# A change to a kernel

A Trainium2 kernel in raw Bass. Each change is traced through the code before it is run; then its result is given, and at the end why.

## The inputs

From the reference program:

~~~python
D_MODEL = 1024
BATCH = 1
SEQ = 256
DEPTH = 2
N_HEADS = 16
HEAD_DIM = D_MODEL // N_HEADS
N_MIXERS = 2
GRID_W = 64
NA_ROWS = 8
NA_COLS = 16
DIL_GROUPS = ((128, 1), (512, 4), (2048, 16))
N_GROUPS = len(DIL_GROUPS)
BAND_BLOCK = 128
D_FF = -(-8 * D_MODEL // (3 * 256)) * 256
RMS_EPS = 1e-6
NEG_INF = -1e30
N_A_LAYERS = (DEPTH + 1) // 2
N_B_LAYERS = DEPTH // 2
MEM_LEN = 256
EPS = 1e-6
N_NORMS = 8
D_FF_2 = 2816
RW_HEADS = 8
RW_HEAD_DIM = 64
RW_WIDTH = RW_HEADS * RW_HEAD_DIM
RW_DECAY_RANK = 64
RW_AAA_RANK = 64
RW_GATE_RANK = 128
RW_LN_EPS = 64e-5
RW_SIZES = (RW_WIDTH, RW_WIDTH, RW_WIDTH, RW_DECAY_RANK, RW_AAA_RANK, RW_GATE_RANK)
RW_IN = 3 * RW_WIDTH + RW_DECAY_RANK + RW_AAA_RANK + RW_GATE_RANK
RT_HEADS = 4
RT_KEY_DIM = 128
RT_VAL_DIM = 128
RT_WIDTH = RT_HEADS * RT_VAL_DIM
RT_CHUNK = 128
RT_ROPE_BASE = 10000.0
RT_SIZES = (RT_HEADS * RT_KEY_DIM, RT_HEADS * RT_KEY_DIM, RT_WIDTH, RT_WIDTH)
RT_IN = 2 * RT_HEADS * RT_KEY_DIM + 2 * RT_WIDTH
def setup_inputs(seed=0):
    out = dict(first_inputs(seed))
    for name, value in second_inputs(seed + 1).items():
        if name != "x":
            out[name + "_2"] = value
    return out
def setup_inputs(seed=0):
    import zlib
    import numpy as np
    out = dict(_drawn_inputs(seed))
    spreads = {}
    factors = {'mem_norm_g_2': 3.376,
     'rw_w2_2': 3.726,
     'rw_a0_2': 3.626,
     'rw_k_k_2': 2.827,
     'rw_ln_g_2': 6.831,
     'rw_ln_b_2': 6.542,
     'rt_gn_g_2': 6.495,
     'rt_gn_b_2': 6.355,
     'dsa_q_norm_g_2': 6.546,
     'dsa_kv_norm_g_2': 8.0,
     'sc_conv_b_2': 55.553}
    for name, (base, spread) in spreads.items():
        noise = np.random.default_rng([zlib.crc32(name.encode()), seed]).standard_normal(out[name].shape)
        drawn = base * np.exp(spread * noise) if base else spread * noise
        out[name] = __import__('jax').numpy.asarray(drawn.astype(out[name].dtype))
    for name, factor in factors.items():
        out[name] = (out[name] * factor).astype(out[name].dtype)
    return out
~~~

## The kernel

This version passes the check below. Parts that the changes do not touch are left out, as marked.

~~~python
from contextlib import ExitStack
import numpy as np
import concourse.bass as bass
from concourse import mybir
P = 128
D = 1024
T = 256
KT = D // P
FF = 2816
FT = FF // P
CHUNK = 2048
HEADS, HD = 16, 64
# ... lines 13 to 18 left out
AXX = mybir.AxisListType.X
STAGES = (
    ("na", 0), ("ffn", 0), ("dil", 0), ("ffn", 1),
    ("ffn", 2), ("rwrt", 0), ("xa", 0), ("ffn", 3),
    ("ffn", 4), ("dsa", 0), ("xa", 1), ("ffn", 5),
# ... lines 24 to 34 left out
CONSTS = [("ident", 128), ("ones", 128), ("blk", 128), ("swap", 128), ("slopes", 16), ("na_mask", 64),
# ... lines 36 to 42 left out
PAIRED = ("ffn", "xa", "dsa", "rwrt")
# ... lines 44 to 50 left out
    two = lambda a: a.reshape(2, P, 512).transpose(1, 0, 2).reshape(P, 1024)
# ... lines 52 to 55 left out
def proj_chunks(kind):
    return {"na": 12, "ffn": FT, "dil": 36, "rwrt": 15, "xa": 6, "dsa": 9}[kind]
def out_tiles(kind):
    return {"na": 8, "ffn": FT, "dil": 8, "rwrt": 8, "xa": 4, "dsa": 8}[kind]
def n_chunks(stages):
    return sum(proj_chunks(k) + out_tiles(k) // 2 for k, _ in stages)
def build_program(nc, stages, wstream, xin, memin, vecs_d, consts_d, rpb, small, out):
    NCH = n_chunks(stages)
    with ExitStack() as ctx:
        def sb(name, shape, dt=F32):
            return ctx.enter_context(nc.sbuf_tensor(name, shape, dt))
        sems = {}
        def sem(name):
            if name not in sems:
# ... lines 70 to 77 stand in the diff
            for n, by in adds.items():
                base[tag, n] = (f"{group}_{n}", count.get((group, n), 0))
                count[group, n] = base[tag, n][1] + by
        for s_, (kind_, _) in enumerate(stages):
            shares(f"s{s_}pre", "pre", {**NORM, "x": KT if s_ else 0})
            shares(f"s{s_}", "ffn" if kind_ == "ffn" else "attn", ADDS[kind_])
            if kind_ == "xa":
                shares(f"s{s_}m", "mem", {**NORM, "n": KT, "ld": 16})
            shares(f"s{s_}post", "post", {"sq": KT, "st": 1, "mv": 1, "rs": 1, "bc": 1, "rb": 1, "ob": 3})
        shares("end", "pre", {"x": KT})
        def sg(tag, n):
            return sem(base[tag, n][0] if (tag, n) in base else f"{tag}_{n}")
        def at(tag, n, value):
            return sg(tag, n), value + (base[tag, n][1] if (tag, n) in base else 0)
# ... lines 92 to 104 left out
        sm = sb("sm", [P, 16])
        Sb = sb("Sb", [P, 2, 512])
        PTb = sb("PTb", [P, 2, 512])
        ar_at = -(-nc.sbuf_base // 64) * 64
        AR = nc.alloc_sbuf_tensor_at("AR", [P, 2 * FT, T], F32R, offset=ar_at)
# ... lines 110 to 114 left out
        slopes = cst[:, 384:400]
        acc = [ctx.enter_context(nc.psum_tensor(f"acc{i}", [P, 512], F32)) for i in range(4)]
# ... lines 117 to 142 left out
        pj_free = sem("pj_free")
# ... lines 144 to 149 left out
        def chunk_loop(eng, w, n, body, peel=0, is_proj=False, last=False):
            g0, p0 = w.g, w.p
            for c in range(peel):
                body(c, g0 + c, (g0 + c) % 3, (g0 + c) // 3, p0 + c, (p0 + c) % 3)
            rest = n - peel
            q = max(0, (rest - 3) // 3) if last else rest // 3
            c0 = peel
            if q > 1:
                with eng.Fori(0, q) as i:
                    for j in range(3):
                        s = c0 + j
                        body(i * 3 + s, i * 3 + (g0 + s), (g0 + s) % 3, i + (g0 + s) // 3,
                             i * 3 + (p0 + s), (p0 + s) % 3)
                c0 += 3 * q
            for c in range(c0, n):
                body(c, g0 + c, (g0 + c) % 3, (g0 + c) // 3, p0 + c, (p0 + c) % 3)
# ... lines 166 to 168 left out
        def mm3(o, slot, b, k_hi, k_lo, first, last, inc=None):
            wh = whi[:, slot, b * P:(b + 1) * P]
            wl = wlo[:, slot, b * P:(b + 1) * P]
            nc.tensor.matmul(o, wh, k_hi, start=first, stop=False, skip_group_check=True)
            nc.tensor.matmul(o, wh, k_lo, start=False, stop=False, skip_group_check=True)
            return nc.tensor.matmul(o, wl, k_hi, start=False, stop=last, skip_group_check=True)
        def mm3t(o, wh, wl, k_hi, k_lo, first, last):
# ... lines 176 to 181 left out
        def tile_fm(bank, half, slot, hs=xh, ls=xl, off=0, lofs=0):
# ... lines 183 to 191 left out
        def pair_tm(bank, slot, hs=xh, ls=xl, off=0, lofs=0):
            for t in range(2):
                tt = slice(t * P, (t + 1) * P)
# ... lines 195 to 199 left out
        def few_tm(bank, half, slot, n):
            for t in range(2):
                tt = slice(t * P, (t + 1) * P)
# ... lines 203 to 208 left out
        def link(dve, ins):
            n_v[0] += 1
            ins.then_inc(vchain, 1)
            dve.wait_ge(vchain, n_v[0])
# ... lines 213 to 242 left out
        def stat_pe(pe, tag, k, src):
# ... lines 244 to 247 left out
            if k == KT - 1:
                x.then_inc(sg(tag, "st"), 1)
# ... lines 250 to 252 left out
        def stats_dve(dve, tag, half=1.0):
            dve.wait_ge(*at(tag, "st", 1))
            nc.vector.tensor_scalar(nt[:, 0:2], mb[:, 510:512], 1.0 / (D * half * half), EPS / (half * half),
                                    ALU.mult, ALU.add).then_inc(sg(tag, "mv"), 1)
        def stats_pool(gp, tag, rs):
            gp.wait_ge(*at(tag, "mv", 1))
            nc.gpsimd.tensor_tensor(rs, nt[:, 0:2], power[:, 0:2], ALU.pow).then_inc(sg(tag, "rs"), 1)
        def bcast_pe(pe, tag, rs):
# ... lines 261 to 264 left out
            last.then_inc(sg(tag, "bc"), 1)
        def bcast_dve(dve, tag, dst):
            dve.wait_ge(*at(tag, "bc", 1))
            nc.vector.tensor_copy(dst, mb[:, 0:T]).then_inc(sg(tag, "rb"), 1)
            dve.wait_ge(*at(tag, "rb", 1))
        def pre_act(act, tag, gain, perm):
            for k in range(KT):
# ... lines 272 to 274 left out
                nc.scalar.activation(SQ[:, k, :] if not perm else perm_view(SQ[:, k, :]),
                                     src if not perm else natural(src), ACT.Square).then_inc(sg(tag, "sq"), 1)
                nc.scalar.activation(xh[:, k, :] if not perm else perm_view(xh[:, k, :]),
                                     src if not perm else natural(src), ACT.Copy,
                                     scale=v(gain, k)).then_inc(sg(tag, "hi"), 1)
        def pre_lo(dve, tag, gain, perm, k):
# ... lines 281 to 283 left out
            nc.vector.scalar_tensor_tensor(f(xl[:, k, :]), n(xT[:, k, :]), v(gain, k), f(xh[:, k, :].bitcast(F32)),
                                           ALU.mult, ALU.subtract).then_inc(sg(tag, "lo"), 1)
# ... lines 286 to 291 left out
        def pre_pe(pe, tag):
            split_tag.append(tag)
# ... lines 294 to 297 left out
            after_chunk.append(lambda: stats_pe(pe, tag))
            after_chunk.append(lambda: bcast_pe(pe, tag, rsc[:, 2:4]))
        def post_act(act, w, tag):
            for b in range(4):
# ... lines 302 to 305 left out
                nc.scalar.activation(SQ[:, 2 * b:2 * b + 2, :].rearrange("p k t -> p (k t)"), acc[b][:, :],
                                     ACT.Square).then_inc(sg(tag, "sq"), 2)
            act_phase(act, w, 1)
        def post_dve(dve, w, tag, gain, half, nxt):
            stats_dve(dve, tag, half)
            bcast_dve(dve, tag, rB[:, :])
            for k in range(KT):
                tmp = Sb[:, k % 2, 0:T]
                link(dve, nc.vector.scalar_tensor_tensor(tmp, acc[k // 2][:, (k % 2) * T:(k % 2 + 1) * T],
                                                         v(gain, k), rB[:, :], ALU.mult, ALU.mult))
                nc.vector.tensor_tensor(xT[:, k, :], xT[:, k, :], tmp, ALU.add).then_inc(sg(nxt[0], "x"), 1)
# ... lines 317 to 322 left out
        def out_pe(pe, w, nk, lo_at, tag, ready):
            post = tag + "post"
            def last_chunk(g):
                gs, k0 = g % 3, nk - 2
                pe.wait_ge(w_lo, g + 1)
                pe.wait_ge(*at(tag, ready, nk))
                for n in range(8):
# ... lines 330 to 334 left out
                    elif n % 2:
                        x.then_inc(sg(post, "ob"), 1)
# ... lines 337 to 342 left out
            def body(c, g, gs, it, p, ps):
                if isinstance(c, int) and c == nk // 2 - 1:
# ... lines 345 to 347 left out
                for kk in range(2):
                    pe.wait_ge(*at(tag, ready, c * 2 + kk + 1))
                    for n in range(8):
                        if isinstance(c, int):
                            kt = 2 * c + kk
                            ah, al = AR[:, kt, :], AR[:, lo_at + kt, :]
                            first = kt == 0 and n % 2 == 0
                        else:
                            ah = AR[:, bass.ds(c * 2 + kk, 1), :]
                            al = AR[:, bass.ds(c * 2 + (kk + lo_at), 1), :]
                            first = False
                        x = mm3(acc[n // 2][:, (n % 2) * T:(n % 2 + 1) * T], gs, kk * 8 + n, ah, al, first, False)
                x.then_inc(w_used, 1)
            n = nk // 2
            chunk_loop(pe, w, n, body, peel=1, last=True)
        def out_act(act, w, nk):
            chunk_loop(act, w, nk // 2 - 1, lambda c, g, gs, it, p, ps: act_hi(act, g, gs, it, c), peel=1, last=True)
        def proj_pe(pe, w, n, tiles):
            def body(c, g, gs, it, p, ps):
# ... lines 367 to 369 left out
                tiles(c, (gs - w.g) % 3, pj[ps], gs).then_inc(w_used, 1)
# ... lines 371 to 373 left out
        def pair_pe(pe, w):
# ... lines 375 to 382 left out
                        last = mm3(pj[(w.p + c) % 3][:, half * T:(half + 1) * T], (w.g + c) % 3, half * KT + k,
                                   xh[:, k, :], xl[:, k, :], k == 0 and half == 0, k == KT - 1)
                    if k == KT - 1:
                        last.then_inc(w_used, 1)
            w.g += 2
            w.p += 2
            after_chunk.pop(0)()
            mid_tile.append(after_chunk.pop(0))
        def attn_pe(pe, tag, units, u0, deep=2, after=lambda i: None):
            def scores(u, U):
                if u >= 2:
                    pe.wait_ge(*at(tag, "sm", u - 1))
                if "ready" in U:
                    pe.wait_ge(pj_free, 3 + U["ready"])
                b = acc[u % 2]
                for lhsT, rhs, c0, n in U["scores"]:
                    last = nc.tensor.matmul(b[:, c0:c0 + n], lhsT, rhs, start=True, stop=True)
                last.then_inc(sg(tag, "s"), 1)
            def transposes(u, U):
                pe.wait_ge(*at(tag, "pn", u + 1))
                if u >= 2:
                    pe.wait_ge(*at(tag, "pts", u - 1))
                for j in range(U["nk"] // P):
                    last = nc.tensor.transpose(acc[2 + u % 2][:, j * P:(j + 1) * P], Sb[:, u % 2, j * P:(j + 1) * P],
                                               ident)
                last.then_inc(sg(tag, "pt"), 1)
            def values(u, U):
# ... lines 410 to 418 stand in the diff
            for i, U in enumerate(units):
                if i + 2 < len(units):
                    scores(u0 + i + 2, units[i + 2])
                transposes(u0 + i, U)
                if i:
                    values(u0 + i - 1, units[i - 1])
                after(i)
            values(u0 + len(units) - 1, units[-1])
        def attn_dve(dve, tag, units, u0, finish, after=lambda i: None, busy=()):
            def softmax_a(u, U):
# ... lines 429 to 444 stand in the diff
                if i - 1 not in busy:
                    softmax_b(u0 + i, U)
                if i + 2 < len(units):
                    softmax_a(u0 + i + 2, units[i + 2])
                if i and units[i - 1]["end"]:
                    finish(units[i - 1]["grp"])
                if i in busy and i + 1 < len(units):
                    softmax_b(u0 + i + 1, units[i + 1])
                after(i)
# ... lines 454 to 463 stand in the diff
                    act.wait_ge(*at(tag, "pv", u - 1))
                n = U["nk"]
                nc.scalar.activation(PTb[:, u % 2, 0:n], acc[2 + u % 2][:, 0:n], ACT.Copy)\
                    .then_inc(sg(tag, "pts"), 1)
            def fin(u, U):
                act.wait_ge(*at(tag, "pv", u + 1))
                finish(U["grp"])
            exps(u0, units[0])
            exps(u0 + 1, units[1])
            for i, U in enumerate(units):
                copy_pt(u0 + i, U)
                if i and units[i - 1]["end"]:
                    fin(u0 + i - 1, units[i - 1])
                if i + 2 < len(units):
                    exps(u0 + i + 2, units[i + 2])
                after(i)
            fin(u0 + len(units) - 1, units[-1])
        def o_bank(grp):
            return (mb, pj[2])[grp % 2][:, 0:T]
        def split_out(tag, perm, o_bank=o_bank):
# ... lines 484 to 487 left out
            def hi(grp):
                nc.scalar.activation(dst(AR[:, grp, :]), src(o_bank(grp)), ACT.Copy).then_inc(sg(tag, "oh"), 1)
            def lo(dve):
                def f(grp):
                    dve.wait_ge(*at(tag, "oh", grp + 1))
                    nc.vector.tensor_tensor(dst(AR[:, 8 + grp, :]), src(o_bank(grp)),
                                            dst(AR[:, grp, :].bitcast(F32)), ALU.subtract)\
                        .then_inc(sg(tag, "od"), 1)
                return f
            return hi, lo
        def ffn(tag):
# ... lines 499 to 503 left out
            def pe_f(pe, w):
# ... lines 505 to 509 left out
                proj_pe(pe, w, FT - 3, tiles)
                out_pe(pe, w, FT, FT, tag, "lo2")
            def dve_f(dve, w):
                def body(c, g, gs, it, p, ps):
                    dve.wait_ge(w_used, g + 1)
                    nc.vector.tensor_tensor(GU.rearrange("p (a t) -> p a t", a=2),
                                            pj[ps][:, :].rearrange("p (a t) -> p a t", a=2),
# ... lines 517 to 519 left out
                    dve.wait_ge(*at(tag, "th", c + 1))
                    nc.vector.scalar_tensor_tensor(A, TH, 1.0, GU[:, 0:T], ALU.add, ALU.mult)\
                        .then_inc(sg(tag, "a"), 1)
                    dve.wait_ge(*at(tag, "a", c + 1))
                    nc.vector.scalar_tensor_tensor(M, A, 0.5, GU[:, T:2 * T], ALU.mult, ALU.mult)\
                        .then_inc(sg(tag, "m"), 1)
                    dve.wait_ge(*at(tag, "hi2", c + 1))
                    nc.vector.tensor_tensor(AR[:, bass.ds(c + FT, 1), :] if not isinstance(c, int) else AR[:, c + FT, :],
                                            M, (AR[:, bass.ds(c, 1), :] if not isinstance(c, int)
                                                else AR[:, c, :]).bitcast(F32),
                                            ALU.subtract).then_inc(sg(tag, "lo2"), 1)
                chunk_loop(dve, w, FT, body, peel=2, is_proj=True)
                out_dve(dve, w, FT)
            def act_f(act, w):
                def body(c, g, gs, it, p, ps):
# ... lines 535 to 539 left out
                    nc.scalar.activation(TH, GU[:, 0:T], ACT.Tanh, scale=0.5).then_inc(sg(tag, "th"), 1)
                    act.wait_ge(*at(tag, "m", c + 1))
                    nc.scalar.activation(AR[:, bass.ds(c, 1), :] if not isinstance(c, int) else AR[:, c, :],
                                         M, ACT.Copy).then_inc(sg(tag, "hi2"), 1)
                chunk_loop(act, w, FT, body, peel=2, is_proj=True)
                out_act(act, w, FT)
            return pe_f, dve_f, act_f
        def mixer(tag, kind):
            take = arena()
            na = kind == "na"
            ntr = 2 if na else 6
            QBs, KBs, VBs = ([take(ntr, T) for _ in range(2)], [take(ntr, T) for _ in range(2)],
                             [take(ntr, 2, P) for _ in range(2)])
            if na:
                NB = take(2, HEADS, T)
                MK = take(64)
            else:
                DM = take(2, 512)
# ... lines 558 to 601 stand in the diff
                    if j == 2:
                        return pair_tm(bank, slot)
                    tile_fm(bank, 0, slot)
                    return tile_fm(bank, 1, slot)
                def proj(c, n):
                    proj_pe(pe, w, n, lambda c0, j, bank, slot: tiles(c0, (c + j) % 3, bank, slot))
                units = all_units(w.p)
                proj(0, NCP)
                pe.wait_ge(*at(tag, "tab", 1))
                attn_pe(pe, tag, units, 0, deep=1, after=lambda u: [proj(c, 1) for c in chunks_behind(u)])
                pe.wait_ge(*at(tag, "od", 8))
                out_pe(pe, w, 8, 8, tag, "od")
            def dve_f(dve, w):
                def evac(ps_, c):
                    dve.wait_ge(w_used, w.g + 1)
                    bank, (i, j) = pj[w.p % 3], divmod(c, 3)
                    QB, KB, VB = QBs[ps_ % 2], KBs[ps_ % 2], VBs[ps_ % 2]
                    qs = 1.0 if na else HD ** -0.5
# ... lines 620 to 622 left out
                    if j < 2:
                        fm(0, QB[:, 2 * i + j, :], qs)
                        x = fm(1, KB[:, 2 * i + j, :], 1.0)
                    else:
                        for t in range(2):
                            x = nc.vector.tensor_scalar(VB[:, 2 * i:2 * i + 2, t, :],
# ... lines 629 to 632 left out
                    w.g += 1
                    w.p += 1
                for c in range(NCP):
                    evac(0, c)
                dve.wait_ge(*at(tag, "tl", 16 * (17 if na else 1)))
                if na:
                    bias = NB.rearrange("p a h (r c) -> p (a h r) c", c=64)
                    link(dve, nc.vector.tensor_tensor(bias, bias, MK[:, None, :].to_broadcast([P, 2 * HEADS * 4, 64]),
# ... lines 641 to 653 stand in the diff
                attn_act(act, tag, all_units(0), 0, hi_f,
                         after=lambda u: [act_phase(act, w, 1, is_proj=True) for _ in chunks_behind(u)])
                out_act(act, w, 8)
            def load(sp):
                if na:
                    for i in range(4):
                        rows = slice(64 * (i % 2), 64 * (i % 2) + 64)
                        for r in range(4):
                            src = bass.AP(tensor=rpb.tensor, offset=(7 - i + r) * 31 + 15,
                                          ap=[[HEADS * 465, 64], [465, HEADS], [1, 64]])
                            sp.dma_start(NB[rows, i // 2, :, r * 64:(r + 1) * 64], src).then_inc(sg(tag, "tl"), 16)
                    sp.dma_start(MK, c_dram("na_mask")).then_inc(sg(tag, "tl"), 16)
                else:
                    sp.dma_start(DM.rearrange("p a n -> p (a n)"), c_dram("dist")).then_inc(sg(tag, "tl"), 16)
            return pe_f, dve_f, act_f, load
        def xattn(tag, kind):
            XH = 4
            take = arena()
            take(16, T)
            MR = take(KT, T)
            MS = take(KT, T)
            Q = take(XH, T)
            Kb = take(XH, T)
            V = take(2, XH * P)
            rM = take(T)
            hi_f, lo_f = split_out(tag, False)
# ... lines 680 to 688 stand in the diff
                    tile_fm(bank, 0, slot, AR, AR, 16, 24)
                    return tile_fm(bank, 1, slot, AR, AR, 16, 24)
                def v_tiles(c, j, bank, slot):
                    return pair_tm(bank, slot, AR, AR, off=16, lofs=24)
                pair_pe(pe, w)
                mid_tile.pop()()
                pe.wait_ge(*at(tag + "pre", "rb", 1))
                stats_pe(pe, mt, MS)
# ... lines 697 to 701 left out
                attn_pe(pe, tag, units, 0)
                out_pe(pe, w, 4, 8, tag, "od")
            def dve_f(dve, w):
                def fm(dst, scaled):
                    def body(c, g, gs, it, p, ps):
                        dve.wait_ge(w_used, g + 1)
                        src = pj[ps][:, :].rearrange("p (a t) -> p a t", a=2)
# ... lines 709 to 720 left out
                for k in range(KT):
                    nc.vector.scalar_tensor_tensor(MR[:, k, :], MR[:, k, :], v("mem_g", k), rM, ALU.mult, ALU.mult)\
                        .then_inc(sg(mt, "n"), 1)
                for k in range(KT):
                    dve.wait_ge(*at(mt, "hi", k + 1))
                    nc.vector.tensor_tensor(AR[:, 24 + k, :], MR[:, k, :], AR[:, 16 + k, :].bitcast(F32),
                                            ALU.subtract).then_inc(sg(mt, "lo"), 1)
                fm(Kb, False)
                def vbody(c, g, gs, it, p, ps):
                    dve.wait_ge(w_used, g + 1)
                    nc.vector.tensor_copy(V[:, :, 2 * c * P:(2 * c + 2) * P],
                                          pj[ps][:, :].rearrange("p (t n) -> p t n", t=2))\
# ... lines 733 to 735 left out
                attn_dve(dve, tag, units, 0, lo_f(dve))
                out_dve(dve, w, 4)
            def act_f(act, w):
                act.wait_ge(*at(mt, "ld", 16))
                for k in range(KT):
                    nc.scalar.activation(MS[:, k, :], MR[:, k, :], ACT.Square).then_inc(sg(mt, "sq"), 1)
                act_phase(act, w, 2, is_proj=True)
                for k in range(KT):
                    act.wait_ge(*at(mt, "n", k + 1))
                    nc.scalar.activation(AR[:, 16 + k, :], MR[:, k, :], ACT.Copy).then_inc(sg(mt, "hi"), 1)
                act_phase(act, w, 4, is_proj=True)
                attn_act(act, tag, units, 0, hi_f)
                out_act(act, w, 4)
            def load(act):
                act.dma_start(MR, memin).then_inc(sg(mt, "ld"), 16)
            return pe_f, dve_f, act_f, load
        def dsa(tag, kind):
# ... lines 753 to 759 left out
            U = take(4, T + 2)
# ... lines 761 to 764 left out
            CT = take(2, P)
# ... lines 766 to 769 left out
            MBs = take(2, T)
            CA = take(2, T)
            M8 = take(2, 8)
            hb, bb, cb_ = HB[:, 0:4, :], HB[:, 4:8, :], HB[:, 8:12, :]
            dst_tiles = [CQ[:, 0], CQ[:, 1], CQ[:, 2], CK, None] + [HB[:, i] for i in range(12)] + [None]
            S = lambda n: sem(f"{tag}_{n}")
            M = Sb[:, 0, 0:T]
            def ql(h):
                return 4 * (h % 2) + h // 2
            units = []
            for h in range(DH):
# ... lines 781 to 790 stand in the diff
                def tiles(c, j, bank, slot):
                    for half in range(2):
                        i = 2 * c + half
                        if i == 4:
                            last = few_tm(bank, half, slot, 8)
                        elif i < 17:
                            last = tile_fm(bank, half, slot)
                    return last
                pair_pe(pe, w)
                for c in range(2, 9):
                    proj_pe(pe, w, 1, lambda c0, j, bank, slot, c=c: tiles(c, j, bank, slot))
# ... lines 802 to 828 left out
                for h in (0, 2, 4, 6, 1, 3, 5, 7):
                    rows = slice(64 * (h % 2), 64 * (h % 2) + 64)
                    bank = acc[2 * (h % 2) + h // 4]
                    last = nc.tensor.matmul(bank[:, (h // 2 % 2) * T:(h // 2 % 2 + 1) * T],
                                            UK[rows, (h // 2) * P:(h // 2 + 1) * P], QT[rows, h // 2, :],
                                            start=True, stop=True)
                last.then_inc(S("ql"), 1)
                for v_ in range(8):
                    t, a = divmod(v_, 4)
                    if v_ >= 2:
                        pe.wait_ge(S("relu"), v_ - 1)
                    for odd in range(2):
                        rows = slice(64 * odd, 64 * odd + 64)
                        last = nc.tensor.matmul(lbank(v_, odd), QI[rows, a, t * P:(t + 1) * P], CK[rows, :],
# ... lines 843 to 846 left out
                attn_pe(pe, tag, units, 0)
                pe.wait_ge(*at(tag, "od", DH))
                for h in range(DH):
                    rows = slice(64 * (h % 2), 64 * (h % 2) + 64)
                    last = nc.tensor.matmul(acc[h // 4][rows, (h // 2 % 2) * T:(h // 2 % 2 + 1) * T],
# ... lines 852 to 855 left out
            def dve_f(dve, w):
# ... lines 857 to 874 left out
                link(dve, nc.vector.tensor_scalar(nt[:, 0:2], mb[:, 508:510], 1.0 / 256, EPS, ALU.mult, ALU.add))
                nc.vector.tensor_scalar(nt[:, 2:4], mb[:, 510:512], 1.0 / 128, EPS, ALU.mult, ALU.add)\
# ... lines 877 to 882 left out
                nc.vector.memset(U[:, :, 0:2], 0.0)
                link(dve, nc.vector.tensor_tensor(U[:, :, 2:T + 2], cb_, hb, ALU.mult))
                dve.wait_ge(S("cn"), 3)
                for k in range(4):
                    y = hb[:, k, :]
                    link(dve, nc.vector.tensor_scalar(y, U[:, k, 0:T], v("cw0", k), v("cb", k), ALU.mult, ALU.add))
# ... lines 889 to 891 left out
                for v_ in range(8):
# ... lines 893 to 904 left out
                    x.then_inc(S("sc"), 1)
                    dve.wait_ge(S("sc"), v_ + 1)
# ... lines 907 to 914 left out
                nc.vector.scalar_tensor_tensor(MBs, MBs, -1e30, CA, ALU.add, ALU.add).then_inc(S("mask"), 1)
                dve.wait_ge(S("mask"), 1)
                attn_dve(dve, tag, units, 0, lambda grp: None)
                for k in range(8):
                    kt = (k + 4) % 8
                    dve.wait_ge(S("oh"), k + 1 if k < 4 else 8)
# ... lines 921 to 924 left out
            def act_f(act, w):
# ... lines 926 to 934 left out
                nc.scalar.activation(CT.rearrange("p a t -> p (a t)"), mb[:, 0:T], ACT.Copy).then_inc(S("qc"), 1)
# ... lines 936 to 939 left out
                for v_ in range(8):
                    act.wait_ge(S("lg"), v_ + 1)
                    if v_ >= 2:
                        act.wait_ge(S("sc"), v_ - 1)
# ... lines 944 to 946 left out
                def fin(grp):
                    nc.scalar.activation(OL[:, grp, :], o_bank(grp), ACT.Copy).then_inc(sg(tag, "od"), 1)
                attn_act(act, tag, units, 0, fin)
                act.wait_ge(S("cv"), 4)
                for k in range(4):
                    nc.scalar.activation(AR[:, 4 + k, :], hb[:, k, :], ACT.Copy).then_inc(S("oh"), 1)
                act.wait_ge(S("o"), 1)
                for k in range(4):
                    nc.scalar.activation(AR[:, k, :], acc[k // 2][:, (k % 2) * T:(k % 2 + 1) * T], ACT.Copy)\
                        .then_inc(S("oh"), 1)
# ... lines 957 to 972 left out
        def rwrt(tag, kind):
# ... lines 974 to 989 left out
            V = f(4096, 4, T)
# ... lines 991 to 1035 left out
            def pe_f(pe, w):
                tt = lambda t: slice(t * P, (t + 1) * P)
# ... lines 1038 to 1101 left out
                for x, src in enumerate((BT, KTt)):
                    for t in range(2):
# ... lines 1104 to 1106 left out
                        last.then_inc(Sx("tt"), 1)
                pe.wait_ge(Sx("bvd"), 1)
                ub = [acc[2], acc[3], pj[2], mb]
                for u in range(16):
                    t, h = divmod(u, 8)
                    rr = hrows(h)
# ... lines 1113 to 1156 left out
                for c in range(4):
# ... lines 1158 to 1176 left out
                    pe.wait_ge(Sx("U"), c + 1)
# ... lines 1178 to 1200 left out
            def dve_f(dve, w):
                nc.vector.memset(Sb[:, 0, 0:1], 0.0)
                nc.vector.memset(Sb[:, 1, 0:1], 0.0).then_inc(Sx("pad"), 1)
# ... lines 1204 to 1236 left out
                for n, i in enumerate((4, 5, 6, 7, 0, 1, 2, 3)):
                    if n:
                        dve.wait_ge(Sx("rot"), n)
                    X = (RQ if i < 4 else RK)[:, i % 4, :]
                    link(dve, nc.vector.tensor_tensor(M2, acc[i // 2][:, (i % 2) * T:(i % 2 + 1) * T], ROS, ALU.mult))
                    link(dve, nc.vector.tensor_tensor(X, X, ROC, ALU.mult))
                    nc.vector.tensor_tensor(X, X, M2, ALU.add).then_inc(Sx("rot"), 1)
# ... lines 1244 to 1301 left out
                pt = lambda a: a.rearrange("p h (t n) -> p h t n", n=P)
# ... lines 1303 to 1337 left out
                for lv in range(6):
                    for g in range(4):
                        us = slice(4 * g, 4 * g + 4)
# ... lines 1341 to 1344 left out
                    for g in range(4):
                        us = slice(4 * g, 4 * g + 4)
# ... lines 1347 to 1349 left out
                        nc.vector.tensor_tensor(Z[:, us, :], Z[:, us, :],
                                                u4((acc[0], acc[1], pj[0], pj[1])[g]), ALU.add).then_inc(Sx("zn"), 1)
                        if lv < 5:
                            nc.vector.tensor_tensor(ZT[g], ZT[g], u4(zb[g]), ALU.add).then_inc(Sx("zt"), 1)
# ... lines 1354 to 1361 left out
                for c in range(4):
# ... lines 1363 to 1372 left out
                    nc.vector.tensor_copy(Uv(t)[cr], acc[2][cr, :].rearrange("p (a n) -> p a n", n=P))\
                        .then_inc(Sx("U"), 1)
# ... lines 1375 to 1387 left out
                for t in range(2):
                    rr = slice(64, 128) if t == 0 else slice(0, 128)
# ... lines 1390 to 1408 left out
            def act_f(act, w):
# ... lines 1410 to 1438 left out
                nc.scalar.activation(fl(E1), fl(L), ACT.Exp).then_inc(Sx("e"), 1)
                nc.scalar.activation(fl(E2), fl(L), ACT.Exp, scale=-1.0).then_inc(Sx("e"), 1)
                nc.scalar.activation(fl(LD), fl(LD), ACT.Exp).then_inc(Sx("e"), 1)
                for n in range(4):
                    x, t = divmod(n, 2)
                    act.wait_ge(Sx("tt"), n + 1)
# ... lines 1445 to 1471 left out
        def _(sp):
# ... lines 1473 to 1476 left out
            sp.dma_start(cst[:, 384:400], c_dram("slopes")).then_inc(loaded, 16)
# ... lines 1478 to 1487 left out
            sp.wait_ge(*at("end", "x", KT))
# ... lines 1489 to 1627 left out
    gains.update(mem_g=w["mem_norm_g_2"], mu=w["rw_mu_2"][0], w0=w["rw_w0_2"][0], a0=w["rw_a0_2"][0],
                 k_k=w["rw_k_k_2"][0], k_a=w["rw_k_a_2"][0], r_k=w["rw_r_k_2"][0], ln_g=w["rw_ln_g_2"][0],
                 ln_b=w["rw_ln_b_2"][0], gn_g=w["rt_gn_g_2"][0], gn_b=w["rt_gn_b_2"][0],
                 qn=w["dsa_q_norm_g_2"][0], kvn=w["dsa_kv_norm_g_2"][0], cw0=w["sc_conv_w_2"][0, 0],
                 cw1=w["sc_conv_w_2"][0, 1], cw2=w["sc_conv_w_2"][0, 2], cb=w["sc_conv_b_2"][0])
# ... lines 1633 to 1635 left out
    return dict(wstream=stream, xin=fm(w["x"][0]), memin=fm(w["mem_2"][0]), vecs=vec, consts=const_tables(),
                rpb=shifted_rows(w["na_rpb"][0].reshape(-1)), small=small)
# ... lines 1638 to 1656 left out
        same = lambda m: (tq[:, None] - tq[None]) % m == 0
# ... lines 1658 to 1671 left out
    same = i[:, None] // 64 == i[None] // 64
# ... lines 1673 to 1682 left out
        at, n = SCOL[name]
# ... lines 1684 to 1699 left out
~~~

## The check

Each version is built for the chip and then run in the instruction-level simulator with its race detector on. The run must end, and the outputs must be finite and agree with the reference within bounds. A version can fail by a data race, a semaphore race, a deadlock, NaN or inf, wrong values, a read of memory that it has not written, or a refusal by the build. The simulator fills memory that was never written with NaN and refuses most reads of bytes that still belong to an earlier tile.

## Change 1, to the kernel above

~~~diff
--- before.py
+++ after.py
@@ -70,8 +70,9 @@
                 sems[name] = ctx.enter_context(nc.semaphore(name))
             return sems[name]
         NORM = {"sq": KT, "hi": KT, "lo": KT, "st": 1, "mv": 1, "rs": 1, "bc": 1, "rb": 1}
-        attn = lambda units, groups: {**{n: units for n in ("s", "sm", "p", "pn", "pt", "pts", "pv")}, "od": groups}
-        ADDS = {"ffn": {n: FT for n in ("th", "a", "m", "hi2", "lo2")}, "na": {**attn(32, 8), "oh": 8},
+        attn = lambda units, groups, H=1: {**{n: units for n in ("s", "sm", "pn", "pt", "pts", "pv")}, "p": H * units,
+                                           "od": groups}
+        ADDS = {"ffn": {n: FT for n in ("th", "a", "m", "hi2", "lo2")}, "na": {**attn(16, 8, 2), "oh": 8},
                 "dil": {**attn(32, 8), "oh": 8}, "xa": {**attn(8, 4), "oh": 4}, "dsa": attn(16, 8), "rwrt": {}}
         base, count = {}, {}
         def shares(tag, group, adds):
@@ -410,9 +411,8 @@
                 pe.wait_ge(*at(tag, "pts", u + 1))
                 if U["grp"] >= deep:
                     pe.wait_ge(*at(tag, "od", U["grp"] + 1 - deep))
-                n = len(U["pv"])
-                for i, (va, c0) in enumerate(U["pv"]):
-                    last = nc.tensor.matmul(U["out"], va, PTb[:, u % 2, c0:c0 + P], start=i == 0, stop=i == n - 1)
+                for va, c0, o, first, fin in U["pv"]:
+                    last = nc.tensor.matmul(o, va, PTb[:, u % 2, c0:c0 + P], start=first, stop=fin)
                 last.then_inc(sg(tag, "pv"), 1)
             scores(u0, units[0])
             scores(u0 + 1, units[1])
@@ -429,16 +429,21 @@
                 dve.wait_ge(*at(tag, "s", u + 1))
                 if u >= 2:
                     dve.wait_ge(*at(tag, "pt", u - 1))
+                H = U["H"]
                 S = Sb[:, u % 2, 0:U["nk"]]
                 link(dve, U["soft"](S, acc[u % 2][:, 0:U["nk"]]))
-                nc.vector.tensor_reduce(sm[:, u % 2:u % 2 + 1], S, AXX, ALU.max, negate=True)\
-                    .then_inc(sg(tag, "sm"), 1)
+                nc.vector.tensor_reduce(sm[:, H * (u % 2):H * (u % 2) + H], S.rearrange("p (a n) -> p a n", a=H), AXX,
+                                        ALU.max, negate=True).then_inc(sg(tag, "sm"), 1)
             def softmax_b(u, U):
-                dve.wait_ge(*at(tag, "p", u + 1))
-                S = Sb[:, u % 2, 0:U["nk"]]
-                r = sm[:, 4 + u % 2:5 + u % 2]
-                link(dve, nc.vector.reciprocal(r, sm[:, 2 + u % 2:3 + u % 2]))
-                nc.vector.tensor_scalar(S, S, r, None, ALU.mult).then_inc(sg(tag, "pn"), 1)
+                H = U["H"]
+                dve.wait_ge(*at(tag, "p", H * (u + 1)))
+                n = U["nk"] // H
+                r = sm[:, 8 + H * (u % 2):8 + H * (u % 2) + H]
+                link(dve, nc.vector.reciprocal(r, sm[:, 4 + H * (u % 2):4 + H * (u % 2) + H]))
+                for a in range(H):
+                    S = Sb[:, u % 2, a * n:(a + 1) * n]
+                    x = nc.vector.tensor_scalar(S, S, r[:, a:a + 1], None, ALU.mult)
+                x.then_inc(sg(tag, "pn"), 1)
             softmax_a(u0, units[0])
             softmax_a(u0 + 1, units[1])
             for i, U in enumerate(units):
@@ -454,10 +459,14 @@
             finish(units[-1]["grp"])
         def attn_act(act, tag, units, u0, finish, after=lambda i: None):
             def exps(u, U):
+                H = U["H"]
                 act.wait_ge(*at(tag, "sm", u + 1))
-                S = Sb[:, u % 2, 0:U["nk"]]
-                nc.scalar.activation(S, S, ACT.Exp, bias=sm[:, u % 2:u % 2 + 1],
-                                     accum_out=sm[:, 2 + u % 2:3 + u % 2]).then_inc(sg(tag, "p"), 1)
+                n = U["nk"] // H
+                for a in range(H):
+                    S = Sb[:, u % 2, a * n:(a + 1) * n]
+                    i = H * (u % 2) + a
+                    nc.scalar.activation(S, S, ACT.Exp, bias=sm[:, i:i + 1],
+                                         accum_out=sm[:, 4 + i:5 + i]).then_inc(sg(tag, "p"), 1)
             def copy_pt(u, U):
                 act.wait_ge(*at(tag, "pt", u + 1))
                 if u >= 2:
@@ -558,44 +567,43 @@
             one_bank = lambda grp: mb[:, 0:T]
             hi_f, lo_f = split_out(tag, not na, one_bank)
             NCP = 3 * ntr // 2
+            UP = 4 if na else 8
             def chunks_behind(u):
-                ps_, i = divmod(u, 8)
-                return range(NCP * i // 6, NCP * (i + 1) // 6) if ps_ < 3 and i < 6 else range(0)
+                ps_, i = divmod(u, UP)
+                n = 3 if na else 6
+                return range(NCP * i // n, NCP * (i + 1) // n) if ps_ < 3 and i < n else range(0)
             def all_units(p0):
-                us = [U for ps_ in range(4) for U in units_of(ps_)]
+                us = [U for ps_ in range(4) for U in (na_units if na else dil_units)(ps_)]
                 for ps_ in range(4):
-                    us[8 * ps_]["ready"] = p0 + NCP * (ps_ + 1)
+                    us[UP * ps_]["ready"] = p0 + NCP * (ps_ + 1)
                 return us
-            def units_of(ps_):
+            def na_units(ps_):
+                QB, KB, VB = QBs[ps_ % 2], KBs[ps_ % 2], VBs[ps_ % 2]
+                heads = (slice(0, 64), slice(64, 128))
+                out_ = []
+                for hl, t in ((0, 0), (0, 1), (1, 0), (1, 1)):
+                    grp, tt, h = 2 * ps_ + hl, slice(t * P, (t + 1) * P), 4 * ps_ + 2 * hl
+                    sc = [(QB[rr, hl, tt], KB[rr, hl, :], a * T, T) for a, rr in enumerate(heads)]
+                    pv = [(VB[:, hl, j, rr], a * T + j * P, one_bank(grp)[rr, tt], j == 0, j == 1)
+                          for j in range(2) for a, rr in enumerate(heads)]
+                    bias = NB[:, t, h:h + 2, :].rearrange("p a n -> p (a n)")
+                    soft = lambda S, ps, b=bias: nc.vector.scalar_tensor_tensor(S, ps, HD ** -0.5, b, ALU.mult, ALU.add)
+                    out_.append(dict(scores=sc, pv=pv, nk=2 * T, H=2, soft=soft, grp=grp, end=t == 1))
+                return out_
+            def dil_units(ps_):
                 QB, KB, VB = QBs[ps_ % 2], KBs[ps_ % 2], VBs[ps_ % 2]
                 out_ = []
-                for hl in range(2):
-                    for hp_ in range(2):
-                        for t in range(2):
-                            h = 4 * ps_ + 2 * hl + hp_
-                            rows = slice(64 * hp_, 64 * hp_ + 64)
-                            grp = 2 * ps_ + hl
-                            tt = slice(t * P, (t + 1) * P)
-                            if na:
-                                sc = [(QB[rows, hl, tt], KB[rows, hl, :], 0, T)]
-                                pv = [(VB[:, hl, j, rows], j * P) for j in range(2)]
-                                nk = T
-                                bias = NB[:, t, h, :]
-                                soft = lambda S, ps, b=bias: nc.vector.scalar_tensor_tensor(
-                                    S, ps, HD ** -0.5, b, ALU.mult, ALU.add)
-                            else:
-                                b = 3 * hl
-                                sc = [(QB[rows, b, tt], KB[rows, b, :], 0, T),
-                                      (QB[rows, b + 1, tt], KB[rows, b + 1, tt], T, P),
-                                      (QB[rows, b + 2, tt], KB[rows, b + 2, tt], T + P, P)]
-                                pv = [(VB[:, b, j, rows], j * P) for j in range(2)]
-                                pv += [(VB[:, b + 1, t, rows], T), (VB[:, b + 2, t, rows], T + P)]
-                                nk = 512
-                                soft = lambda S, ps, t=t, h=h: nc.vector.scalar_tensor_tensor(
-                                    S, DM[:, t, :], slopes[:, h:h + 1], ps, ALU.mult, ALU.add)
-                            o = one_bank(grp)[rows, tt]
-                            out_.append(dict(scores=sc, pv=pv, nk=nk, soft=soft, out=o, grp=grp,
-                                             end=hp_ == 1 and t == 1))
+                for hl, hp_, t in ((a, b, c) for a in range(2) for b in range(2) for c in range(2)):
+                    h, grp, b = 4 * ps_ + 2 * hl + hp_, 2 * ps_ + hl, 3 * hl
+                    rows, tt = slice(64 * hp_, 64 * hp_ + 64), slice(t * P, (t + 1) * P)
+                    sc = [(QB[rows, b, tt], KB[rows, b, :], 0, T),
+                          (QB[rows, b + 1, tt], KB[rows, b + 1, tt], T, P),
+                          (QB[rows, b + 2, tt], KB[rows, b + 2, tt], T + P, P)]
+                    vs = [VB[:, b, 0, rows], VB[:, b, 1, rows], VB[:, b + 1, t, rows], VB[:, b + 2, t, rows]]
+                    pv = [(va, j * P, one_bank(grp)[rows, tt], j == 0, j == 3) for j, va in enumerate(vs)]
+                    soft = lambda S, ps, t=t, h=h: nc.vector.scalar_tensor_tensor(
+                        S, DM[:, t, :], slopes[:, h:h + 1], ps, ALU.mult, ALU.add)
+                    out_.append(dict(scores=sc, pv=pv, nk=512, H=1, soft=soft, grp=grp, end=hp_ == 1 and t == 1))
                 return out_
             def pe_f(pe, w):
                 def tiles(c, j, bank, slot):
@@ -641,13 +649,13 @@
                                                       ALU.add))
                 nc.vector.tensor_copy(nt[:, 8:9], rsc[:, 2:3]).then_inc(sg(tag, "tab"), 1)
                 def behind(u):
-                    ps_ = u // 8
+                    ps_ = u // UP
                     for c in chunks_behind(u):
                         if ps_ and c == 0:
-                            dve.wait_ge(*at(tag, "pv", 8 * ps_))
+                            dve.wait_ge(*at(tag, "pv", UP * ps_))
                         evac(ps_ + 1, c)
                 attn_dve(dve, tag, all_units(0), 0, lo_f(dve), after=behind,
-                         busy=[u for u in range(32) if len(chunks_behind(u))])
+                         busy=[u for u in range(4 * UP) if len(chunks_behind(u))])
                 out_dve(dve, w, 8)
             def act_f(act, w):
                 act_phase(act, w, NCP, is_proj=True)
@@ -680,9 +688,10 @@
             rs = nt[:, 12:14]
             mt = tag + "m"
             units = [dict(scores=[(Q[:, h, t * P:(t + 1) * P], Kb[:, h, :], 0, T)],
-                          pv=[(V[:, j, h * P:(h + 1) * P], j * P) for j in range(2)], nk=T,
+                          pv=[(V[:, j, h * P:(h + 1) * P], j * P, o_bank(h)[:, t * P:(t + 1) * P], j == 0, j == 1)
+                              for j in range(2)], nk=T, H=1,
                           soft=lambda S, ps: nc.vector.tensor_scalar(S, ps, P ** -0.5, None, ALU.mult),
-                          out=o_bank(h)[:, t * P:(t + 1) * P], grp=h, end=t == 1)
+                          grp=h, end=t == 1)
                      for h in range(XH) for t in range(2)]
             def pe_f(pe, w):
                 def k_tiles(c, j, bank, slot):
@@ -781,10 +790,11 @@
                 for t in range(2):
                     units.append(dict(
                         scores=[(QL[:, ql(h), t * P:(t + 1) * P], CQ[:, 2, :], 0, T)],
-                        pv=[(CT[:, j, :], j * P) for j in range(2)], nk=T,
+                        pv=[(CT[:, j, :], j * P, o_bank(h)[:, t * P:(t + 1) * P], j == 0, j == 1) for j in range(2)],
+                        nk=T, H=1,
                         soft=lambda s_, ps, t=t: nc.vector.scalar_tensor_tensor(s_, ps, 64 ** -0.5, MBs[:, t, :],
                                                                                ALU.mult, ALU.add),
-                        out=o_bank(h)[:, t * P:(t + 1) * P], grp=h, end=t == 1))
+                        grp=h, end=t == 1))
             def lbank(v_, odd):
                 return ([pj[2], mb] if odd else [pj[0], pj[1]])[v_ % 2][:, 0:T]
             def pe_f(pe, w):
~~~

### Trace

1. The diff, hunk by hunk.
- `attn`/`ADDS`: `na` shares 16 units, `p` counts 2 per unit, `od` and `oh` stay 8.
- `values`: each `pv` entry now carries output, start and stop.
- `softmax_a`/`softmax_b`: `sm` columns 0:4 hold maxima, 4:8 sums, 8:12 reciprocals, with `H` columns per unit.
- `exps`: `H` activations, each raising `p`.
- `mixer`: `UP` is 4 for `na`; `chunks_behind`, `ready`, `behind` and `busy` follow it. `na_units` puts two heads in one 512-column unit; `dil_units` rewrites the old code.
- `xattn`, `dsa`: the new tuple form with `H=1`.

2. Counts. `na_units` gives 4 units per pass, over 4 passes 16, which matches `attn(16, 8, 2)`. `exps` raises `p` twice per unit, 32 in all, and `softmax_b` waits for 2, 4, ..., 32. Groups are `2 * ps_ + hl`, 0 to 7, each ending at `t == 1`, so there are 8 `oh` and 8 `od`. For `dil`, 32 units with `H=1` keep the old totals. The counts agree.

3. Does `sm` overlap itself? With `H=2`, unit 0 uses 0:2, 4:6, 8:10, and unit 1 uses 2:4, 6:8, 10:12. The tile is `sb("sm", [P, 16])`. Reuse of the maxima by unit 2 follows `softmax_b` of unit 0, which waited for `p` = 2, so both activations had read their bias. The sums of unit 2 are written after `sm` 3, raised after the linked reciprocal of unit 0 read the old sums. That closes.

4. Shapes. `NB[:, t, h:h + 2, :]` is 2 x 256 contiguous elements, 512 wide like `S` and `acc[u % 2][:, 0:512]`. Head `h + a` pairs with rows `64 * a`, as `hp_` did before. Four transposes fill `acc[2 + u % 2]`, 512 fp32, exactly one bank. `PTb` is 512 wide. In `pv`, `a * T + j * P` addresses head a, key block j. The operands fit.

5. Can the interleaved value groups clear each other? The order is (j0, a0) start, (j0, a1) start, (j1, a0), (j1, a1). Outputs are `mb` partitions 0:64 and 64:128, different quadrants. The Trainium skill (PSUM) says a first matmul clears only the quadrants that it writes in the bank, so the second start leaves the first group's bits alone. The t=1 unit starts after t=0 has finished, and only bits are cleared. That closes.

6. Scores: the matmuls for a=0 and a=1 contract over partitions 0:64 and 64:128 and both write `acc[u % 2]` over all 128 output partitions. Is that two row tiles in one bank? Yes. The PSUM page says two TensorE writes from different row tiles of one tiling mode into one bank and quadrant raise a collision. The old unit had one head and so one row range. `dsa` puts odd and even heads in different banks in both `ql` and `lbank`. This is a real hazard on the chip. Whether the simulator's detector reports two writes of one engine is not shown. It stays open as a possible conflict.

7. Slot and group order with ends every 2 units and `deep=1`. `values(2)` has grp 1 and waits `od` 1. That comes from `finish(0)` in DVE trip 2, which waits `oh` 1 from ACT `fin` of unit 1, which waits `pv` 2 from `values(1)` in PE trip 2. `values(2)` itself is in PE trip 3. `transposes(2)` in PE trip 2 needs `pn` 3, given by `softmax_b(2)`, which comes before `finish(0)`. There is no cycle here.

8. Projection chunks. For `na`, `ntr` is 2, so `NCP = 3 * ntr // 2` = 3. The new `chunks_behind` has `n = 3`: u=0 gives chunk 0, u=1 chunk 1, u=2 chunk 2, u=3 none. In the old code the ranges `3 * i // 6` to `3 * (i + 1) // 6` gave chunk 0 at i=1, chunk 1 at i=3, chunk 2 at i=5, out of 8 units.

9. Is every chunk of pass 1 projected before the scores of pass 1 wait for it? `us[UP * ps_]["ready"] = p0 + NCP * (ps_ + 1)` sets unit 4 to `p0 + 6`. `scores` runs `pe.wait_ge(pj_free, 3 + U["ready"])`, so unit 4 waits for `p0 + 9`.

The increments of `pj_free` are left out, but unit 0 fixes the offset. It waits for `p0 + 6` when only `p0 + 3` chunks have been projected, so the passing code must start `pj_free` at least 3 ahead, and 3 is the number of `pj` banks. With that offset the wait for unit 4 means that all 6 chunks from `p0` have been evacuated.

10. PE by hand:
- Before the loop: scores 0 and 1.
- Trip 0: `scores(2)`, `transposes(0)`, `after(0)` projects pass-1 chunk 0.
- Trip 1: `scores(3)`, `transposes(1)`, `values(0)`, `after(1)` projects chunk 1.
- Trip 2: `if i + 2 < len(units): scores(u0 + i + 2, units[i + 2])` is `scores(4)`, first in the trip, while `after(i)`, which would project chunk 2, is last in the trip.

At the wait, 3 + 2 chunks have been projected, so `pj_free` can reach `p0 + 8`, below `p0 + 9`.

11. Can another queue supply the missing count? DVE evacuates chunk 2 in `behind(2)` through `evac`, which begins `dve.wait_ge(w_used, w.g + 1)`. That increment comes from PE's `proj_pe` for chunk 2, behind the blocked `scores(4)` in the same stream. DVE moreover stops earlier: `softmax_a(4)` in trip 2 waits for `s` 5, which `scores(4)` would raise. ACT reaches `exps(4)` and waits for `sm` 5. No queue can go on, so the cycle closes.

12. Was the old order clear of this? `scores(8)` ran in trip 6 and the last chunk came from `after(5)`, one trip before; `i < 6` out of 8 left the two units of lookahead. The new `n = 3` out of 4 leaves one. For `dil`, `n = 6` and `UP = 8` keep the old order, with 9 chunks done by `after(5)`.

13. `xattn` and `dsa` tuples: with `H=1` the rearrangement gives [P, 1, n], and start and stop fall at j=0 and j=1 as before. These close.

14. Weighing. The lookahead deadlock holds on every schedule in the very first stage, `("na", 0)`, at the third trip of the attention loop. The shared bank of step 6 is met earlier in time, at unit 0, but it concerns two in-order matmuls of one engine, and it is open whether the detector reports it. The forecast is a hang in the `na` mixer, PE held at `pj_free` for a chunk that it has not projected, with a bank conflict as the second possibility.

Verdict before the run: it deadlocks (chance of passing: 3 in 100).

### Result

The version failed with a data race.

~~~text
PsumBankConflict: PSUM bank conflict (core 0): PE WRITE(acc0) and the earlier PE WRITE(acc0) both use PSUM bank 0, partitions 0-31, and nothing orders them: the earlier instruction is PE instruction #163 and engine PE is only synchronized with PE instructions through #162. PSUM collision: two Tensor Engine matmuls from different row tiles (stationary operands at SBUF partitions 0 and 64, tiling mode 64x128) write the same PSUM bank quadrant (partitions 0-127 and 0-127) without ordering. The PE array runs different row tiles of one tiling mode concurrently; on trn2 this is NRT error 1004 (PSUM_COLLISION) at 4 or more fp32 columns per matmul and silently wrong sums at 1-2 columns.
Prior Instruction I-6337 :  PE Matmult wait:S[pj_free]>=6 out=[dt.float32@acc0_set:[[512, 128], [1, 256]]] in=[dt.float32@F0_50_set+1024:[[21248, 64], [1, 256]], dt.float32@F0_50_set:[[21248, 64], [1, 128]]] start_tensor_calc=True stop_tensor_calc=True tile_size=(64, 128) tile_position=(0, 0) 
Current Instruction I-6338 :  PE Matmult out=[dt.float32@acc0_set+256:[[512, 128], [1, 256]]] in=[dt.float32@F0_50_set+1360896:[[21248, 64], [1, 256]], dt.float32@F0_50_set+1359872:[[21248, 64], [1, 128]]] start_tensor_calc=True stop_tensor_calc=True tile_size=(64, 128) tile_position=(64, 0)  update:S[attn_s]++1
~~~

## Trying a fix

Step 6 found this: I-6337 and I-6338 are unit 0's two scores, row tiles 0 and 64, both into acc0, unordered. A completion wait between them keeps the 512-column unit. The deadlock of steps 8 to 11 sits behind it; finishing three chunks in two trips cures that.

~~~diff
--- before.py
+++ after.py
@@ -71,6 +71,6 @@
             return sems[name]
         NORM = {"sq": KT, "hi": KT, "lo": KT, "st": 1, "mv": 1, "rs": 1, "bc": 1, "rb": 1}
-        attn = lambda units, groups, H=1: {**{n: units for n in ("s", "sm", "pn", "pt", "pts", "pv")}, "p": H * units,
-                                           "od": groups}
+        attn = lambda units, groups, H=1: {**{n: units for n in ("sm", "pn", "pt", "pts", "pv")}, "s": H * units,
+                                           "p": H * units, "od": groups}
         ADDS = {"ffn": {n: FT for n in ("th", "a", "m", "hi2", "lo2")}, "na": {**attn(16, 8, 2), "oh": 8},
                 "dil": {**attn(32, 8), "oh": 8}, "xa": {**attn(8, 4), "oh": 4}, "dsa": attn(16, 8), "rwrt": {}}
@@ -397,5 +397,8 @@
                     pe.wait_ge(pj_free, 3 + U["ready"])
                 b = acc[u % 2]
-                for lhsT, rhs, c0, n in U["scores"]:
+                for a, (lhsT, rhs, c0, n) in enumerate(U["scores"]):
+                    if a and U["H"] > 1:
+                        last.then_inc(sg(tag, "s"), 1)
+                        pe.wait_ge(*at(tag, "s", U["H"] * u + a))
                     last = nc.tensor.matmul(b[:, c0:c0 + n], lhsT, rhs, start=True, stop=True)
                 last.then_inc(sg(tag, "s"), 1)
@@ -427,5 +430,5 @@
         def attn_dve(dve, tag, units, u0, finish, after=lambda i: None, busy=()):
             def softmax_a(u, U):
-                dve.wait_ge(*at(tag, "s", u + 1))
+                dve.wait_ge(*at(tag, "s", U["H"] * (u + 1)))
                 if u >= 2:
                     dve.wait_ge(*at(tag, "pt", u - 1))
@@ -571,5 +574,5 @@
             def chunks_behind(u):
                 ps_, i = divmod(u, UP)
-                n = 3 if na else 6
+                n = 2 if na else 6
                 return range(NCP * i // n, NCP * (i + 1) // n) if ps_ < 3 and i < n else range(0)
             def all_units(p0):
~~~

The second score matmul now starts after the first has completed. Each `na` unit raises `s` twice, 32 in all, as `ADDS` and DVE now count. Chunks 0, then 1 and 2, follow units 0 and 1, so `scores(4)` finds six evacuated. Two chunks behind one unit already occur in `dil`. The remaining risks are a check on the interleaved value groups in `mb` and a left-out wait in the weight split; both look smaller than the faults cured. Chance of passing: 83 in 100.

The patched version passed the check.

The passing run confirms that a completion wait between the two score matmuls removes the conflict that was reported; the patched version was not run on a chip. It cures the fault but gives up the overlap of the two row tiles, which separate banks could keep. No run showed the deadlock that the try states flatly: that rests on left-out increments of `pj_free`, and no run tested `n = 2` alone.

## Why change 1 failed

The Trainium skill's PSUM page and the message agree on the rule: different row tiles of one tiling mode run concurrently, so queue order does not order their writes to one bank and quadrant, and disjoint columns do not help. A chip would be harmed: the page measured an error at 4 or more fp32 columns, and each matmul here has 256. Before the change a `na` unit held one head, and the bank's next use waited on `sm`.

The trace in hindsight. Step 6 found the pair and the rule, then left it open: "Whether the simulator's detector reports two writes of one engine is not shown." The check fails a version for a data race, and the PSUM page gives the collision for exactly two such TensorE writes. Step 14 calls them "two in-order matmuls of one engine", though start order does not separate row tiles. It also ranked the third trip's hang above a conflict that it placed at unit 0.

Steps 9 and 10 overstate the hang. They infer that `pj_free` starts "at least 3 ahead", then use exactly 3 to cap it at `p0 + 8`. The message's `pj_free>=6` confirms unit 0's wait, not the offset. The hang is likely, but the run ended before it could show. Step 11 also misplaces ACT: in trip 2 `copy_pt(2)` comes before `exps(4)` and waits for `pt` 3, which `transposes(2)` raises behind the blocked `scores(4)`, so ACT would stop there and not reach `exps(4)`. The patched version avoids the order that would cause it: with `n = 2`, trip 0 projects chunk 0 and trip 1 chunks 1 and 2, before `scores(4)`.

To carry over. When a change leaves two matmuls from different row tiles, such as those whose stationary operands start at partitions 0 and 64, with no wait between them, check whether they write the same PSUM bank and quadrant. If they do and are of one tiling mode, give them different banks, a completion wait or an explicit drain; disjoint columns and TensorE queue order do not separate row tiles of one tiling mode.
